# A change to a kernel

A Trainium2 kernel in Tile for eight cores. Each change is traced through the code before it is run; then its result is given, and at the end why.

## The inputs

From the reference program:

~~~python
D_MODEL = 2048
BATCH = 1
SEQ = 512
DEPTH = 1
CHUNK = 64
PLE_DIM = 256
D_MIX = D_MODEL
RET_WIDTH = D_MIX // 2
DIFF_WIDTH = D_MIX - RET_WIDTH
RET_HEADS = 8
RET_DV = RET_WIDTH // RET_HEADS
RET_DK = RET_DV // 2
DIFF_HEADS = 8
DIFF_DV = DIFF_WIDTH // DIFF_HEADS
DIFF_DH = DIFF_DV // 2
Q_BLOCK = 128
ROPE_BASE = 10000.0
EPS = 1e-6
RET_Q_COLS = RET_HEADS * RET_DK
RET_K_COLS = RET_HEADS * RET_DK
RET_V_COLS = RET_WIDTH
RET_G_COLS = RET_WIDTH
DIFF_Q_COLS = DIFF_HEADS * 2 * DIFF_DH
DIFF_K_COLS = DIFF_HEADS * 2 * DIFF_DH
DIFF_V_COLS = DIFF_WIDTH
DIFF_G_COLS = DIFF_WIDTH
D_IN = RET_Q_COLS + RET_K_COLS + RET_V_COLS + RET_G_COLS + DIFF_Q_COLS + DIFF_K_COLS + DIFF_V_COLS + DIFF_G_COLS
kernel_name = 'hybrid_retention_diffattn_layer'
F32 = jnp.float32
_first_inputs = setup_float32
_narrow_inputs = setup_float32
~~~

The reference program's inputs, by name, type and shape, before any split over the cores:

~~~text
x: bfloat16 [1, 512, 2048]
p: bfloat16 [1, 1, 512, 256]
attn_norm: bfloat16 [1, 2048]
w_in: bfloat16 [1, 2048, 7168]
ret_gn: bfloat16 [1, 1024]
diff_qn: bfloat16 [1, 64]
diff_kn: bfloat16 [1, 64]
diff_lq1: bfloat16 [1, 64]
diff_lk1: bfloat16 [1, 64]
diff_lq2: bfloat16 [1, 64]
diff_lk2: bfloat16 [1, 64]
diff_subln: bfloat16 [1, 128]
w_out: bfloat16 [1, 2048, 2048]
ple_norm: bfloat16 [1, 2048]
w_ple_gate: bfloat16 [1, 2048, 2048]
w_ple_proj: bfloat16 [1, 256, 2048]
~~~

## The kernel

This version passes the check below.

~~~python
import math
import random
import numpy as np
import ml_dtypes
import concourse.bass as bass
from concourse import mybir
from concourse.libnrt import PhysicalAddress, get_dma_mask_from_physical, logical_to_physical_core_id
F32 = mybir.dt.float32
BF = mybir.dt.bfloat16
AF = mybir.ActivationFunctionType
OP = mybir.AluOpType
AX = mybir.AxisListType
P = 128
S = 512
D = 2048
NT = S // P
NK = D // P
EPS = 1e-6
LAM_INIT = 0.8 - 0.6 * math.exp(-0.3 * 0)
NEG = -1.0e30
GROUPS = [list(range(8))]
def input_shard_spec():
    return {}
def _rope_pack():
    inv_freq = 10000.0 ** (-np.arange(32, dtype=np.float64) / 32)
    ang = np.arange(S, dtype=np.float64)[None, :] * inv_freq[:, None]
    cos = np.tile(np.cos(ang), (4, 1))
    sin = np.concatenate([np.sin(ang), -np.sin(ang)] * 2, axis=0)
    return np.concatenate([cos, sin], axis=1).astype(np.float32).astype(ml_dtypes.bfloat16)
def _decay_pack():
    out = np.zeros((8, 128, 512), np.float64)
    j = np.arange(128)[:, None]
    i = np.arange(512)[None, :]
    dist = np.abs(i - j)
    keep = (j // 64) <= (i // 64)
    for h in range(8):
        lg = np.log1p(-np.exp2(-5.0 - h))
        out[h] = np.where(keep, np.exp(dist * lg), 0.0) * (64.0 ** -0.5)
    return out.astype(np.float32).astype(ml_dtypes.bfloat16)
I32 = mybir.dt.int32
KAPPA = 2.0 ** -40
SS_MAX = 2.0 ** 48
LAM_MAX = 2.0 ** 92
EXP_MAX = 88.0
class _Sched:
    LAT = 0.15
    def __init__(self):
        self.ops = []
        self.writer = {}
        self.touch = {}
    def op(self, eng, dur, emit, reads=(), writes=(), at=0.0, bias=0.0, holds=(), late=None):
        i = len(self.ops)
        deps = set()
        for n in (*reads, *writes):
            if n in self.writer:
                deps.add(self.writer[n])
        for n in writes:
            self.writer[n] = i
        for n in {*reads, *writes, *holds}:
            if n.startswith("P:"):
                self.touch.setdefault(n, []).append(i)
        engs = eng if isinstance(eng, dict) else {eng: dur}
        self.ops.append(dict(engs=engs, emit=emit, deps=deps, at=at, bias=bias, late=late,
                             ps=sorted(n for n in {*reads, *writes, *holds} if n.startswith("P:"))))
        return i
    def best(self, tries, spread, *args):
        rng = random.Random(1)
        kept = None
        for k in range(tries):
            self.run([0.0 if k == 0 else rng.uniform(0.0, spread) for _ in self.ops], *args)
            end = max(self.fin[i] + o["late"] for i, o in enumerate(self.ops) if o["late"] is not None)
            if kept is None or end < kept[0]:
                kept = end, self.fin, self.order, self.bank_of
        _, self.fin, self.order, self.bank_of = kept
        return self.order
    def run(self, jitter, start, banks_free, pins):
        ops = self.ops
        n = len(ops)
        succ = [[] for _ in range(n)]
        for i, o in enumerate(ops):
            for d in o["deps"]:
                succ[d].append(i)
        tail = [0.0] * n
        for i in reversed(range(n)):
            tail[i] = min(ops[i]["engs"].values()) + max(
                [self.LAT + tail[j] for j in succ[i]], default=0.0) + ops[i]["bias"] + jitter[i]
        free = {}
        fin, eng_of = {}, {}
        self.order, self.bank_of = None, None
        left = {k: len(v) for k, v in self.touch.items()}
        bank_of, bank_at = dict(pins), dict(banks_free)
        bank_live = {p: 0.0 for p in pins}
        todo = set(range(n))
        wait = [len(o["deps"]) for o in ops]
        ready = [i for i in range(n) if wait[i] == 0]
        order = []
        while ready:
            best = {}
            for i in ready:
                o = ops[i]
                new = [p for p in o["ps"] if p not in bank_of]
                bank_t = 0.0
                if new:
                    avail = sorted(t for b, t in bank_at.items())
                    if len(avail) < len(new):
                        continue
                    bank_t = avail[len(new) - 1]
                for e, d in o["engs"].items():
                    t = max(o["at"], bank_t)
                    for k in o["deps"]:
                        same = eng_of[k] == e
                        lat = 0.0 if same and e == "PE" else 0.13 if same else self.LAT
                        if e == "PE" and same and not any(p in ops[k]["ps"] for p in o["ps"]):
                            lat = 0.0
                        t = max(t, fin[k] + lat)
                    t = max(t, free.get(e, start.get(e, start[None])))
                    if len(o["engs"]) > 1:
                        t2 = t + d
                        m = best.get(("alt", i))
                        if m is None or t2 < m[0]:
                            best[("alt", i)] = (t2, t, e)
                    else:
                        best[("one", i)] = (t + d, t, e)
            per = {}
            for (_, i), (f, t, e) in best.items():
                per.setdefault(e, []).append((t, i, f))
            pick = None
            for e, c in per.items():
                t0 = min(t for t, _, _ in c)
                t, i, f = min((x for x in c if x[0] <= t0 + 0.02), key=lambda x: (-tail[x[1]], x[1]))
                if pick is None or t < pick[0]:
                    pick = (t, i, f, e)
            if pick is None:
                self.fin = dict.fromkeys(range(n), 1e9)
                return None
            t, i, f, e = pick
            ready.remove(i)
            todo.discard(i)
            o = ops[i]
            for p in o["ps"]:
                if p not in bank_of:
                    b = min(bank_at, key=lambda x: (bank_at[x], x))
                    del bank_at[b]
                    bank_of[p] = b
                    bank_live[p] = 0.0
                bank_live[p] = max(bank_live[p], f)
                left[p] -= 1
                if left[p] == 0:
                    bank_at[bank_of[p]] = bank_live[p] + 0.1
            fin[i], eng_of[i] = f, e
            free[e] = f
            order.append((t, i, e))
            for j in succ[i]:
                wait[j] -= 1
                if wait[j] == 0:
                    ready.append(j)
        assert not todo
        self.fin = fin
        self.order = sorted(order)
        self.bank_of = bank_of
        return self.order
def kernel(tc, ins, outs):
    nc = tc.nc
    out = outs[0][0]
    x = ins["x"][0]
    w_in = ins["w_in"][0]
    w_out = ins["w_out"][0]
    w_g = ins["w_ple_gate"][0]
    w_p = ins["w_ple_proj"][0]
    p_in = ins["p"][0, 0]
    rope_d = nc.inline_tensor(_rope_pack(), name="krope")
    ident_d = nc.inline_tensor(np.eye(128, dtype=np.float32).astype(ml_dtypes.bfloat16), name="kident")
    decay_d = nc.inline_tensor(_decay_pack(), name="kdecay")
    def after(inst, earlier):
        tc.add_manual_dep(inst.ins, earlier.ins.name,
                          mybir.DependencyInfo(mybir.DependencyClass.NoSync, mybir.DependencyReason.DATA),
                          reason="issue order")
        return inst
    from contextlib import ExitStack
    with ExitStack() as es:
        cp = es.enter_context(tc.sbuf_pool(name="const", bufs=1))
        sqp = es.enter_context(tc.sbuf_pool(name="squares", bufs=6))
        wk = es.enter_context(tc.sbuf_pool(name="work", bufs=3))
        psp = es.enter_context(tc.psum_pool(name="psum", bufs=1))
        count = [0]
        def bank(b, shape, dtype):
            count[0] += 1
            return psp.tile(shape, dtype, name=f"ps{count[0]}", offset=2048 * b)
        mall = [cp.tile([P, 8, 2, P], BF, name=f"mall{t}") for t in range(NT)]
        hall = [cp.tile([P, 9, 129], I32, name=f"hall{t}") for t in range(NT)]
        oall = [cp.tile([P, 8, 256], BF, name=f"oall{t}") for t in range(NT)]
        xr = [cp.tile([P, 2, S], BF, name=f"xr{g}") for g in range(NK // 2)]
        w1 = [cp.tile([P, 3, P], BF, name=f"w1_{k}") for k in range(NK)]
        wqk = [cp.tile([P, 4, 2, 64], BF, name=f"wqk{i}") for i in range(4)]
        wv = [cp.tile([P, n, P], BF, name=f"wv{i}") for i, n in enumerate((4, 4, 8))]
        anorm = cp.tile([P, NK], BF, name="anorm")
        def load_x(g):
            nc.sync.dma_start_transpose(out=xr[g][:], in_=x[:, g * 2 * P:(g + 1) * 2 * P])
        w_seg = w_in.rearrange("(k p) (s c) -> p k s c", p=P, s=7)
        w_qk = w_in[:, 0:1024].rearrange("(k p) (s c) -> p k s c", p=P, s=2)
        def load_w1(k, eng, r):
            eng.dma_start(out=w1[k][:], in_=w_seg[:, k, 3:6, bass.ds(r * P, P)])
        def load_qk(i, eng, r):
            for j in range(2):
                eng.dma_start(out=wqk[i][:, :, j, :], in_=w_qk[:, 4 * i:4 * i + 4, j, bass.ds(r * 64, 64)])
        E = mybir.EngineType
        tab0 = cp.tile([P, 1], F32, name="tab0")
        junkw = cp.tile([P, S], BF, name="junkw")
        def load_v(i, eng, r):
            eng.dma_start(out=wv[i][:], in_=w_seg[:, 4 * i:4 * i + 4, 1, bass.ds(r * P, P)])
        load_x(0)
        with tc.manual_schedule(engines={E.Activation, E.DVE}):
            apid = nc.scalar.partition_id()
            nc.vector.memset(tab0[:], 1.0)
            nc.vector.memset(junkw[:], 0.0)
            load_w1(0, nc.scalar, apid)
            load_w1(1, nc.scalar, apid)
            nc.scalar.activation(tab0[:], tab0[:], AF.Sqrt)
            load_w1(2, nc.scalar, apid)
            load_w1(3, nc.scalar, apid)
            load_qk(0, nc.scalar, apid)
            load_v(0, nc.scalar, apid)
        nc.sync.dma_start_transpose(out=anorm[:], in_=ins["attn_norm"][0].rearrange("(k p) -> k p", p=P))
        load_x(1)
        load_x(2)
        pid = nc.sync.partition_id()
        gpid = nc.gpsimd.partition_id()
        for g in range(2, NK // 2):
            if g > 2:
                load_x(g)
            load_w1(2 * g, nc.sync, pid)
            load_w1(2 * g + 1, nc.sync, pid)
        vecs = cp.tile([22, P], BF, name="vecs")
        ident = cp.tile([P, P], BF, name="ident")
        rot = cp.tile([P, P], BF, name="rot")
        rk = cp.tile([P, S], BF, name="rk")
        nc.gpsimd.memset(rk[64:128, :], 0.0)
        rope = cp.tile([P, 1024], BF, name="rope")
        lq = cp.tile([P, 4, 64], BF, name="lq")
        decay = cp.tile([P, 512], BF, name="decay")
        nc.sync.dma_start(out=wv[2][:], in_=w_seg[:, 8:16, 1, bass.ds(pid * P, P)])
        wgt = [cp.tile([P, 4, 2, P], BF, name=f"wgt{i}") for i in range(4)]
        def load_wgt(i):
            for j, seg in enumerate((2, 6)):
                nc.sync.dma_start(out=wgt[i][:, :, j, :], in_=w_seg[:, 4 * i:4 * i + 4, seg, bass.ds(pid * P, P)])
        load_wgt(0)
        load_wgt(1)
        nc.sync.dma_start(out=rope[:], in_=rope_d[:, :])
        nc.sync.dma_start(out=decay[:], in_=decay_d[bass.ds(pid, 1), :, :].rearrange("a p c -> p (a c)"))
        load_wgt(2)
        load_wgt(3)
        pT = cp.tile([P, 2, S], BF, name="pT")
        nc.sync.dma_start_transpose(out=pT[:], in_=p_in[:, :])
        wpj = cp.tile([P, 2, 256], BF, name="wpj")
        nc.sync.dma_start(
            out=wpj[:], in_=w_p.rearrange("(q p) c -> p q c", p=P)[:, :, bass.ds(pid * 256, 256)])
        wo = cp.tile([P, 2, 8, 256], BF, name="wo")
        nc.sync.dma_start(
            out=wo[:].rearrange("p a r c -> p (a r) c"),
            in_=w_out.rearrange("(q p) c -> p q c", p=P)[:, :, bass.ds(pid * 256, 256)])
        xcol = cp.tile([P, NT, 256], BF, name="xcol")
        nc.sync.dma_start(
            out=xcol[:], in_=x.rearrange("(t p) c -> p t c", p=P)[:, :, bass.ds(pid * 256, 256)])
        wg = cp.tile([P, NK, 256], BF, name="wg")
        nc.sync.dma_start(
            out=wg[:], in_=w_g.rearrange("(q p) c -> p q c", p=P)[:, :, bass.ds(pid * 256, 256)])
        ones = cp.tile([P, 1], BF, name="ones")
        nc.gpsimd.memset(ones[:], 1.0)
        ones2 = cp.tile([P, 2], BF, name="ones2")
        nc.gpsimd.memset(ones2[:], 0.0)
        nc.gpsimd.memset(ones2[0:64, 0:1], 1.0)
        nc.gpsimd.memset(ones2[64:128, 1:2], 1.0)
        mlhs = cp.tile([P, P], BF, name="mlhs")
        nc.gpsimd.memset(mlhs[:], 0.0)
        nc.gpsimd.memset(mlhs[0:1, 0:64], 1.0)
        mrhs = cp.tile([P, 64], BF, name="mrhs")
        nc.gpsimd.memset(mrhs[:], 0.0)
        nc.gpsimd.memset(mrhs[0:1, :], NEG)
        qz = [cp.tile([P, S], BF, name=f"qz{c}") for c in range(2)]
        nc.gpsimd.memset(qz[0][64:128, :], 0.0)
        nc.gpsimd.memset(qz[1][0:64, :], 0.0)
        nc.gpsimd.dma_start(out=vecs[16:17, :], in_=ins["ret_gn"][:, bass.ds(gpid * P, P)])
        nc.gpsimd.dma_start(out=vecs[17:18, :], in_=ins["diff_subln"][:, :])
        nc.gpsimd.dma_start(
            out=vecs[18:20, :], in_=ins["ple_norm"][0, bass.ds(gpid * 256, 256)].rearrange("(k p) -> k p", p=P))
        for c in range(2):
            nc.gpsimd.dma_start(out=vecs[20:21, c * 64:(c + 1) * 64], in_=ins["diff_qn"][:, :])
            nc.gpsimd.dma_start(out=vecs[21:22, c * 64:(c + 1) * 64], in_=ins["diff_kn"][:, :])
        for n, key in enumerate(["diff_lq1", "diff_lq2", "diff_lk1", "diff_lk2"]):
            nc.gpsimd.dma_start(out=lq[:, n, :], in_=ins[key][0:1, :].broadcast_to([P, 64]))
        nc.gpsimd.dma_start(out=ident[:], in_=ident_d[:, :])
        for i in range(4):
            nc.gpsimd.tensor_copy(rot[:, 32 * i:32 * i + 32], ident[:, 32 * (i ^ 1):32 * (i ^ 1) + 32])
        cosT = rope[:, 0:512]
        sinT = rope[:, 512:1024]
        with tc.manual_schedule(engines={E.PE, E.Activation, E.DVE, E.Pool}):
            warm = bank(4, [P, S], F32)
            for _ in range(8):
                nc.tensor.matmul(warm[:], junkw[:, 0:P], junkw[:], start=True, stop=True)
            gcol = cp.tile([P, 22], F32, name="gcol")
            nc.vector.tensor_copy(gcol[:, 0:16], anorm[:])
            xT = [cp.tile([P, S], BF, name=f"xT{k}") for k in range(NK)]
            a_q = bank(0, [P, S], F32)
            a_kv = [bank(1 + i, [P, 2, 2, P], F32) for i in range(2)]
            a_r = bank(3, [P, S], F32)
            a_v = bank(6, [P, NT, P], F32)
            a_s = bank(5, [P, NT], F32)
            def prepare(g):
                for kk in range(2):
                    nc.vector.tensor_scalar(xT[2 * g + kk][:], xr[g][:, kk, :], gcol[:, 2 * g + kk:2 * g + kk + 1], None,
                                            OP.mult)
                sq = [sqp.tile([P, S], BF, name="sq") for _ in range(2)]
                for kk in range(2):
                    nc.scalar.activation(sq[kk][:], xr[g][:, kk, :], AF.Square)
                squares.append(sq)
            def add_squares(g):
                s0, s1 = squares[g]
                nc.vector.tensor_tensor(s0[:], s0[:], s1[:], OP.add)
                for t in range(NT):
                    nc.tensor.matmul(a_s[:, t:t + 1], s0[:, t * P:(t + 1) * P], ones[:],
                                     start=(g == 0 and t == 0), stop=(g == NK // 2 - 1 and t == NT - 1))
            def project_r(k):
                nc.tensor.matmul(a_r[:], wqk[k // 4][:, k % 4, :, :].rearrange("p a c -> p (a c)"), xT[k][:],
                                 start=(k == 0), stop=(k == NK - 1))
            def project_v(k):
                w = wv[2][:, k - 8, :] if k >= 8 else wv[k // 4][:, k % 4, :]
                for t in range(NT):
                    nc.tensor.matmul(a_v[:, t, :], xT[k][:, t * P:(t + 1) * P], w,
                                     start=(k == 0 and t == 0), stop=(k == NK - 1 and t == NT - 1))
            def project1(k):
                nc.tensor.matmul(a_q[:], w1[k][:, 0, :], xT[k][:], start=(k == 0), stop=(k == NK - 1))
                for t in range(NT):
                    nc.tensor.matmul(a_kv[t // 2][:, t % 2, :, :].rearrange("p a c -> p (a c)"),
                                     xT[k][:, t * P:(t + 1) * P],
                                     w1[k][:, 1:3, :].rearrange("p a c -> p (a c)"),
                                     start=(k == 0 and t % 2 == 0), stop=(k == NK - 1 and t % 2 == 1))
            paced = cp.tile([P, NK // 2], BF, name="paced")
            def pace(g):
                nc.gpsimd.tensor_copy(paced[:, g:g + 1], xr[g][:, 0, 0:1])
            pace(2)
            load_qk(1, nc.gpsimd, gpid)
            pace(3)
            load_v(1, nc.gpsimd, gpid)
            pace(4)
            load_qk(2, nc.gpsimd, gpid)
            pace(5)
            load_qk(3, nc.gpsimd, gpid)
            squares = []
            for g in range(NK // 2):
                prepare(g)
                project1(2 * g)
                project1(2 * g + 1)
                if g == 1:
                    for k in range(4):
                        project_r(k)
                elif g == 2:
                    for k in range(4):
                        project_v(k)
                elif g == 3:
                    for k in range(4, 8):
                        project_r(k)
                elif g == 4:
                    for k in range(4, 8):
                        project_v(k)
                if g == 7:
                    add_squares(6)
                    add_squares(7)
                elif g:
                    add_squares(g - 1)
            for k in range(8, NK):
                project_r(k)
        cc = es.enter_context(tc.collective(
            replica_groups=GROUPS, shared_outs=[t_[:] for t_ in (*mall, *hall, *oall)], sems=12))
        sd = _Sched()
        tiles = {}
        def sb(name, shape, dtype):
            if name not in tiles:
                tiles[name] = cp.tile(shape, dtype, name=name)
            return tiles[name]
        def pt(name, shape=(P, S), dtype=F32):
            if name not in tiles:
                tiles[name] = bank(sd.bank_of[name], list(shape), dtype)
            return tiles[name]
        def mm(n, out, lhsT, rhs, start, stop):
            nc.tensor.matmul(out, lhsT, rhs, start=start, stop=stop)
        def PE(cols, emit, r, w, **k):
            return sd.op("PE", cols / 1950.0, emit, r, w, **k)
        def AC(dur, emit, r, w, **k):
            return sd.op("ACT", dur, emit, r, w, **k)
        def VE(dur, emit, r, w, **k):
            return sd.op("DVE", dur, emit, r, w, **k)
        def small(emit, r, w, **k):
            return sd.op("DVE", 0.072, emit, r, w, **k)
        def evac(n, out, src, r, w, scale=None, bf=False, **k):
            a = 0.07 + n / 1200.0 + (0.09 if scale is not None else 0.0)
            d = 0.07 + n / (1920.0 if bf and scale is None else 960.0) + (0.06 if scale is not None else 0.0)
            def emit(e):
                if e == "ACT":
                    if scale is None:
                        nc.scalar.copy(out(), src())
                    else:
                        nc.scalar.activation(out(), src(), AF.Copy, scale=scale())
                elif scale is None:
                    nc.vector.tensor_copy(out(), src())
                else:
                    nc.vector.tensor_scalar(out(), src(), scale(), None, OP.mult)
            return sd.op({"ACT": a, "DVE": d}, 0, emit, r, w, **k)
        T0 = 23.8
        T1 = 25.9
        AT = dict(wv1=24.4, wgt0=26.6, wgt1=28.1, rope=28.8, decay=29.2, lq=20.0, wgt2=30.6, wgt3=32.1, wpj=33.4, wo=36.6,
                  xcol=37.4, wg=40.5)
        PE(30, lambda e: nc.tensor.transpose(pt("P:vec", (P, 22), BF)[:], vecs[0:22, :], ident[0:22, 0:22]), [], ["P:vec"])
        small(lambda e: nc.vector.tensor_scalar(gcol[:, 16:17], pt("P:vec")[:, 16:17], P ** 0.5, None, OP.mult),
              ["P:vec"], ["gc0"])
        small(lambda e: nc.vector.tensor_scalar(gcol[:, 17:18], pt("P:vec")[:, 17:18], P ** 0.5 * (1.0 - LAM_INIT), None,
                                                OP.mult), ["P:vec"], ["gc1"])
        small(lambda e: nc.vector.tensor_copy(gcol[:, 18:20], pt("P:vec")[:, 18:20]), ["P:vec"], ["gc16"])
        small(lambda e: nc.vector.tensor_scalar(gcol[:, 20:21], pt("P:vec")[:, 20:21], 64.0 ** -0.5, None, OP.mult),
              ["P:vec"], ["gc20"])
        small(lambda e: nc.vector.tensor_copy(gcol[:, 21:22], pt("P:vec")[:, 21:22]), ["P:vec"], ["gc21"])
        vtok = cp.tile([P, NT], F32, name="vtok")
        rs = cp.tile([P, NT], F32, name="rs")
        rs2 = cp.tile([P, NT], F32, name="rs2")
        rsk = cp.tile([P, NT], F32, name="rsk")
        epsb = cp.tile([P, NT, 2], F32, name="epsb")
        nc.gpsimd.memset(epsb[:, :, 1], P * EPS * KAPPA * KAPPA)
        mhalf = cp.tile([P, 2], F32, name="mhalf")
        nc.gpsimd.memset(mhalf[:], -0.5)
        epsv64 = cp.tile([P, NT, 2], F32, name="epsv64")
        small(lambda e: nc.vector.tensor_scalar(vtok[:], a_s[:], 1.0 / D, EPS, OP.mult, OP.add), [], ["vtok"], holds=["P:as"])
        AC(0.1, lambda e: nc.scalar.activation(rs[:], vtok[:], AF.Sqrt), ["vtok"], ["rs0"], bias=1.0)
        small(lambda e: nc.vector.reciprocal(rs[:], rs[:]), ["rs0"], ["rs"])
        small(lambda e: nc.vector.tensor_tensor(rs2[:], rs[:], rs[:], OP.mult), ["rs"], ["rs2"])
        small(lambda e: nc.vector.tensor_scalar(rsk[:], rs[:], KAPPA, None, OP.mult), ["rs"], ["rsk"])
        small(lambda e: nc.vector.tensor_scalar(epsb[:, :, 0], vtok[:], P * EPS, None, OP.mult), ["vtok"], ["epsb"])
        for c in range(2):
            small(lambda e, c=c: nc.vector.tensor_scalar(epsv64[:, :, c], vtok[:], 64 * EPS, None, OP.mult),
                  ["vtok"], [f"epsv64{c}"])
        E64 = ["epsv640", "epsv641"]
        dv = cp.tile([P, NT, P], BF, name="dv")
        kn = cp.tile([P, S], BF, name="kn")
        ksq = cp.tile([P, NT, 2, 64], F32, name="ksq")
        kss = cp.tile([P, NT, 2], F32, name="kss")
        kr = cp.tile([P, NT, 2], F32, name="kr")
        kt = cp.tile([P, NT, 2, 64], BF, name="kt")
        for hf in range(2):
            AC(0.27, lambda e, hf=hf: nc.scalar.activation(
                ksq[:, 2 * hf:2 * hf + 2, :, :].rearrange("p t a c -> p t (a c)"), a_kv[hf][:, :, 0, :], AF.Square),
                [f"kv{hf}"], [f"ksq{hf}"], holds=[f"P:kv{hf}"])
        VE(0.6, lambda e: nc.vector.reduce_sum(kss[:], ksq[:], AX.X), ["ksq0", "ksq1"], ["kss0"])
        small(lambda e: nc.vector.tensor_tensor(kss[:], kss[:], epsv64[:], OP.add), ["kss0", *E64], ["kss"])
        AC(0.1, lambda e: nc.scalar.activation(kr[:], kss[:], AF.Sqrt, scale=1.0 / 64), ["kss"], ["kr0", "sq1"])
        VE(0.12, lambda e: nc.vector.reciprocal(kr[:], kr[:]), ["kr0"], ["kr"])
        for hf in range(2):
            sl = slice(2 * hf, 2 * hf + 2)
            VE(0.34, lambda e, hf=hf, sl=sl: nc.vector.tensor_tensor(
                kt[:, sl, :, :], a_kv[hf][:, :, 0, :].rearrange("p t (a c) -> p t a c", a=2),
                kr[:, sl, :].unsqueeze(3).broadcast_to([P, 2, 2, 64]), OP.mult), ["kr"], [f"kt{hf}"], holds=[f"P:kv{hf}"])
            for t in (2 * hf, 2 * hf + 1):
                PE(128, lambda e, t=t: nc.tensor.transpose(
                    pt("P:kT", (P, S), BF)[:, t * P:(t + 1) * P], kt[:, t, :, :].rearrange("p a c -> p (a c)"), ident[:]),
                    [f"kt{hf}"], ["P:kT"])
        evac(512, lambda: kn[:], lambda: pt("P:kT")[:], ["P:kT", "gc21"], ["kn"], scale=lambda: gcol[:, 21:22], bf=True)
        qsq = cp.tile([P, S], BF, name="qsq")
        qss = cp.tile([P, NT, 2], F32, name="qss")
        qr = cp.tile([P, NT, 2], F32, name="qr")
        AC(0.48, lambda e: nc.scalar.activation(qsq[:], a_q[:], AF.Square), [], ["qsq"], holds=["P:aq"])
        for t in range(NT):
            PE(40, lambda e, t=t: nc.tensor.matmul(
                pt("P:qs", (P, NT, 2))[:, t, :], qsq[:, t * P:(t + 1) * P], ones2[:], start=True, stop=True),
                ["qsq"], ["P:qs"])
        small(lambda e: nc.vector.tensor_tensor(qss[:], pt("P:qs")[:], epsv64[:], OP.add), ["P:qs", *E64], ["qss"])
        AC(0.1, lambda e: nc.scalar.activation(qr[:], qss[:], AF.Sqrt, scale=1.0 / 64), ["qss"], ["qr0", "sq2"], bias=2.0)
        VE(0.12, lambda e: nc.vector.reciprocal(qr[:], qr[:]), ["qr0"], ["qr"])
        for c in range(2):
            r = slice(64 * c, 64 * c + 64)
            def qz_emit(e, c=c, r=r):
                if e == "ACT":
                    nc.scalar.activation(qz[c][r, :], a_q[r, :], AF.Copy, scale=gcol[r, 20:21])
                else:
                    nc.vector.tensor_scalar(qz[c][r, :], a_q[r, :], gcol[r, 20:21], None, OP.mult)
            sd.op({"ACT": 0.57, "DVE": 0.66}, 0, qz_emit, ["gc20"], [f"qz{c}"], holds=["P:aq"])
        tab = cp.tile([P, 1], F32, name="tab")
        AC(1.4, lambda e: nc.scalar.activation(tab[:], ones2[:, 0:1], AF.Exp), ["sq1", "sq2", "rs0"], ["tab"], bias=3.0)
        lm = cp.tile([P, 2, 64], F32, name="lm")
        ls = cp.tile([P, 2], F32, name="ls")
        le = cp.tile([P, 2], F32, name="le")
        lamc = cp.tile([P, 1], F32, name="lamc")
        VE(0.2, lambda e: nc.vector.tensor_tensor(lm[:], lq[:, 0:2, :], lq[:, 2:4, :], OP.mult), [], ["lm"], at=AT["lq"])
        VE(0.2, lambda e: nc.vector.reduce_sum(ls[:], lm[:], AX.X), ["lm"], ["ls0"])
        small(lambda e: nc.vector.tensor_scalar(ls[:], ls[:], EXP_MAX, None, OP.min), ["ls0"], ["ls"])
        AC(0.1, lambda e: nc.scalar.activation(le[:], ls[:], AF.Exp), ["ls", "tab"], ["le"])
        small(lambda e: nc.vector.scalar_tensor_tensor(
            lamc[:], le[:, 1:2], -LAM_INIT, le[:, 0:1], OP.add, OP.subtract), ["le"], ["lc0"])
        small(lambda e: nc.vector.tensor_scalar(
            lamc[:], lamc[:], -LAM_MAX, LAM_MAX, OP.max, OP.min), ["lc0"], ["lamc"])
        def scaled(n, out, src, col, r, w, **k):
            def emit(e):
                if e == "ACT":
                    for i in range(n):
                        nc.scalar.activation(out[:, i, :], src[:, i, :], AF.Copy, scale=col[:, i:i + 1])
                else:
                    nc.vector.tensor_tensor(out, src, col.unsqueeze(2).broadcast_to([P, n, P]), OP.mult)
            return sd.op({"ACT": 0.25 * n, "DVE": 0.07 + n * P / 960}, 0, emit, r, w, **k)
        for hf in range(2):
            sl = slice(2 * hf, 2 * hf + 2)
            scaled(2, dv[:, sl, :], a_kv[hf][:, :, 1, :], rsk[:, sl], ["rsk"], [f"dv{2 * hf}", f"dv{2 * hf + 1}"],
                   holds=[f"P:kv{hf}"])
        z = cp.tile([P, S], BF, name="z")
        rA = cp.tile([P, S], BF, name="rA")
        rB = cp.tile([P, S], BF, name="rB")
        evac(512, lambda: z[:], lambda: a_r[:], [], ["z"], at=T1, holds=["P:ar"])
        VE(0.34, lambda e: nc.vector.tensor_tensor(rA[:], z[:], cosT, OP.mult), ["z"], ["rA"], at=AT["rope"])
        VE(0.34, lambda e: nc.vector.tensor_tensor(rB[:], z[:], sinT, OP.mult), ["z"], ["rB"], at=AT["rope"])
        rv = cp.tile([P, NT, P], BF, name="rv")
        for k in range(8, NK):
            PE(512, lambda e, k=k: project_v(k), [], ["rvp"], at=AT["wv1"], holds=["P:av"])
        for hf in range(2):
            sl = slice(2 * hf, 2 * hf + 2)
            scaled(2, rv[:, sl, :], a_v[:, sl, :], rs2[:, sl], ["rvp", "rs2"], [f"rv{2 * hf}", f"rv{2 * hf + 1}"],
                   holds=["P:av"])
        u = [cp.tile([P, 2, P], BF, name=f"u{t}") for t in range(NT)]
        for h in range(2):
            for k in range(0, NK, 2):
                for t in (2 * h, 2 * h + 1):
                    def g_emit(e, k=k, t=t):
                        ps = pt(f"P:g{t // 2}", (P, 2, 2 * P))[:, t % 2, :]
                        for kk in (k, k + 1):
                            nc.tensor.matmul(ps, xT[kk][:, t * P:(t + 1) * P],
                                             wgt[kk // 4][:, kk % 4, :, :].rearrange("p a c -> p (a c)"),
                                             start=(kk == 0 and t % 2 == 0), stop=(kk == NK - 1 and t % 2 == 1))
                    PE(512, g_emit, [], [f"P:g{h}", f"g{h}"], at=AT[f"wgt{k // 4}"], bias=-0.01 * h)
        def silus():
            tab2 = cp.tile([P, 1], F32, name="tab2")
            AC(1.4, lambda e: nc.scalar.activation(tab2[:], ones2[:, 0:1], AF.Silu),
               ["le", *(f"e{t}{c}" for t in range(NT) for c in range(2))], ["tab2"])
            for t in range(NT):
                AC(0.36, lambda e, t=t: nc.scalar.activation(
                    u[t][:].rearrange("p a c -> p (a c)"), pt(f"P:g{t // 2}")[:, t % 2, :], AF.Silu,
                    scale=rs[:, t:t + 1]), [f"g{t // 2}", "rs", "tab2"], [f"u{t}"], holds=[f"P:g{t // 2}"])
        ssm = cp.tile([P, NT, 2], F32, name="ssm")
        def squares_of(t, a, scale):
            def emit(e):
                nc.scalar.activation(wk.tile([P, P], BF, name="j2")[:], pt(f"P:o{a}")[:, t, :], AF.Square,
                                     scale=scale() if scale else 1.0, accum_out=ssm[:, t, a:a + 1])
            AC(0.3, emit, [f"o{a}{t}"], [f"ss{t}{a}"], holds=[f"P:o{a}"])
        rd = []
        for t in range(NT):
            nk = (t + 1) * P
            one = nk <= 256
            names = [f"P:s{t}"] if one else [f"P:s{t}0", f"P:s{t}1"]
            def sc(c, t=t, nk=nk, one=one):
                return (pt(f"P:s{t}", (P, 2, 256))[:, c, 0:nk] if one else pt(f"P:s{t}{c}")[:, 0:nk])
            mx = cp.tile([P, 2], F32, name=f"mx{t}")
            l2 = cp.tile([P, 2], F32, name=f"l2{t}")
            ngm = cp.tile([P, 2], F32, name=f"ngm{t}")
            r2 = cp.tile([P, 2], F32, name=f"r2{t}")
            for c in range(2):
                def s_emit(e, c=c, t=t, nk=nk, one=one, sc=sc):
                    nc.tensor.matmul(sc(c), qz[c][:, t * P:(t + 1) * P], kn[:, 0:nk],
                                     start=(c == 0 or not one), stop=False)
                    nc.tensor.matmul(sc(c)[:, nk - 64:nk], mlhs[:], mrhs[:], start=False, stop=(c == 1 or not one))
                PE(nk + 64, s_emit, [f"qz{c}", "kn"], [names[0 if one else c]])
                if not one:
                    VE(0.07 + nk / 960, lambda e, c=c, mx=mx, sc=sc: nc.vector.reduce_max(mx[:, c:c + 1], sc(c), AX.X),
                       [names[c]], [f"mx{t}{c}"])
            if one:
                VE(0.07 + 2 * nk / 960, lambda e, t=t, nk=nk, mx=mx: nc.vector.reduce_max(
                    mx[:], pt(f"P:s{t}")[:, :, 0:nk], AX.X), names, [f"mx{t}0", f"mx{t}1"])
            small(lambda e, t=t, mx=mx, ngm=ngm: nc.vector.scalar_tensor_tensor(
                ngm[:], mx[:], -1.0, qr[:, t, :], OP.mult, OP.mult), [f"mx{t}0", f"mx{t}1", "qr"], [f"ngm{t}"])
            ee = [lambda t=t, c=c: sb(f"e{t}{c}", [P, (t + 1) * P], BF) for c in range(2)]
            for c in range(2):
                AC(nk / 1200 + 0.33, lambda e, c=c, t=t, sc=sc, ee=ee, ngm=ngm, l2=l2: nc.scalar.activation(
                    ee[c]()[:], sc(c), AF.Exp, bias=ngm[:, c:c + 1], scale=qr[:, t, c:c + 1], accum_out=l2[:, c:c + 1]),
                    [names[0 if one else c], f"ngm{t}", "tab"], [f"e{t}{c}"])
            small(lambda e, r2=r2, l2=l2: nc.vector.reciprocal(r2[:], l2[:]), [f"e{t}0", f"e{t}1"], [f"rl{t}"])
            sl = cp.tile([P, 1], F32, name=f"sl{t}")
            rd.append(r2)
            small(lambda e, r2=r2, l2=l2, sl=sl: nc.vector.scalar_tensor_tensor(
                sl[:], r2[:, 1:2], l2[:, 0:1], lamc[:], OP.mult, OP.mult), [f"rl{t}", "lamc"], [f"sl{t}"])
            a0 = lambda t=t: sb(f"a0{t}", [P, (t + 1) * P], BF)
            VE(0.13 + nk / 960, lambda e, a0=a0, ee=ee, sl=sl: nc.vector.scalar_tensor_tensor(
                a0()[:], ee[1]()[:], sl[:], ee[0]()[:], OP.mult, OP.add), [f"sl{t}", f"e{t}0", f"e{t}1"], [f"a0{t}"])
            for kb in range(t + 1):
                PE(128, lambda e, t=t, kb=kb, a0=a0: nc.tensor.transpose(
                    pt(f"P:t{t}", (P, S), BF)[:, kb * P:(kb + 1) * P], a0()[:, kb * P:(kb + 1) * P], ident[:]),
                    [f"a0{t}"], [f"P:t{t}"])
            ats = lambda t=t: sb(f"at{t}", [P, (t + 1) * P], BF)
            evac(nk, lambda ats=ats: ats()[:], lambda t=t, nk=nk: pt(f"P:t{t}")[:, 0:nk], [f"P:t{t}"], [f"at{t}"], bf=True)
            for kb in range(t + 1):
                PE(128, lambda e, t=t, kb=kb, ats=ats: nc.tensor.matmul(
                    pt("P:o1", (P, NT, P))[:, t, :], ats()[:, kb * P:(kb + 1) * P], dv[:, kb, :],
                    start=(kb == 0), stop=(kb == t)),
                    [f"at{t}", f"dv{kb}"], ["P:o1", f"o1{t}"])
            squares_of(t, 1, lambda r2=r2: r2[:, 0:1])
        silus()
        rz = cp.tile([P, S], BF, name="rz")
        PE(512, lambda e: nc.tensor.matmul(pt("P:rot")[:], rot[:], rB[:], start=True, stop=True), ["rB"], ["P:rot"])
        VE(0.6, lambda e: nc.vector.tensor_tensor(rz[:], pt("P:rot")[:], rA[:], OP.add), ["P:rot", "rA"], ["rz"])
        sd.op({"ACT": 0.5, "DVE": 0.27}, 0, lambda e: (nc.scalar.copy if e == "ACT" else nc.vector.tensor_copy)(
            rk[0:64, :], rz[64:128, :]), ["rz"], ["rk"])
        pts = [cp.tile([P, S - b * P], BF, name=f"pt{b}") for b in range(NT)]
        for b in range(NT):
            n = S - b * P
            PE(n, lambda e, b=b, n=n: nc.tensor.matmul(
                pt(f"P:rs{b}")[:, 0:n], rk[:, b * P:(b + 1) * P], rz[:, b * P:S], start=True, stop=True),
                ["rk"], [f"P:rs{b}"])
            VE(0.07 + n / 960, lambda e, b=b, n=n: nc.vector.tensor_tensor(
                pts[b][:], pt(f"P:rs{b}")[:, 0:n], decay[:, 0:n], OP.mult), [f"P:rs{b}"], [f"pt{b}"], at=AT["decay"])
        for t in range(NT):
            for b in range(t + 1):
                PE(128, lambda e, t=t, b=b: nc.tensor.matmul(
                    pt("P:o0", (P, NT, P))[:, t, :], pts[b][:, (t - b) * P:(t - b + 1) * P], rv[:, b, :],
                    start=(b == 0), stop=(b == t)),
                    [f"pt{b}", f"rv{b}"], ["P:o0", f"o0{t}"])
            squares_of(t, 0, None)
        fns = {}
        for t in range(NT):
            vv = cp.tile([P, 2], F32, name=f"vv{t}")
            fin = cp.tile([P, 1], F32, name=f"fin{t}")
            small(lambda e, vv=vv, t=t: nc.vector.tensor_tensor(vv[:], ssm[:, t, :], epsb[:, t, :], OP.add),
                  [f"ss{t}0", f"ss{t}1", "epsb"], [f"vv{t}"])
            small(lambda e, fin=fin, t=t: nc.vector.tensor_scalar(
                fin[:], ssm[:, t, 1:2], SS_MAX, rd[t][:, 0:1], OP.is_lt, OP.mult), [f"ss{t}1"], [f"fin{t}"])
            sd.op("POOL", 0.68, lambda e, vv=vv: nc.gpsimd.tensor_tensor(vv[:], vv[:], mhalf[:], OP.pow),
                  [f"vv{t}"], [f"pw{t}"])
            small(lambda e, vv=vv, fin=fin: nc.vector.tensor_tensor(vv[:, 1:2], vv[:, 1:2], fin[:], OP.mult),
                  [f"pw{t}", f"fin{t}"], [f"fn{t}"])
            fns[0, t] = (lambda vv=vv: vv[:, 0:1]), f"pw{t}"
            fns[1, t] = (lambda vv=vv: vv[:, 1:2]), f"fn{t}"
        mt = [cp.tile([P, 2, P], BF, name=f"mm{t}") for t in range(NT)]
        ms = [cp.tile([P, 2, P], BF, name=f"ms{t}") for t in range(NT)]
        def send(t, src, emit, slot, out, bias=0.0):
            sd.op("POOL", 0.05, emit, src, [f"trig{slot}"], bias=bias)
            sd.op("DMA", 1.46, lambda e: None, [f"trig{slot}"], [f"sent{slot}"])
            sd.op(f"W{slot}", 0.55, lambda e: None, [f"sent{slot}"], [out])
        for t in range(NT):
            for a in range(2):
                fn_, tok = fns[a, t]
                VE(0.21, lambda e, a=a, t=t, fn_=fn_: nc.vector.scalar_tensor_tensor(
                    mt[t][:, a, :], pt(f"P:o{a}")[:, t, :], fn_(), u[t][:, a, :], OP.mult, OP.mult),
                    [f"o{a}{t}", tok, f"u{t}"], [f"mt{t}{a}"], holds=[f"P:o{a}"])
                PE(128, lambda e, a=a, t=t: nc.tensor.transpose(
                    pt(f"P:m{t}{a}", (P, P), BF)[:], mt[t][:, a, :], ident[:]), [f"mt{t}{a}"], [f"P:m{t}{a}"])
                evac(128, lambda a=a, t=t: ms[t][:, a, :], lambda a=a, t=t: pt(f"P:m{t}{a}")[:],
                     [f"P:m{t}{a}", f"gc{a}"], [f"ms{t}{a}"], scale=lambda a=a: gcol[:, 16 + a:17 + a], bf=True)
            def m_emit(e, t=t):
                cc.remote_dma_broadcast_einops(
                    mall[t][:].rearrange("p r a c -> p r (a c)"), ms[t][:].rearrange("p a c -> p (a c)"),
                    remote_sem=cc.sems[t], repeat="R p f -> S p R f")
                cc.wait_inc(cc.sems[t], 16, acquire=[mall[t][:]])
            send(t, [f"ms{t}0", f"ms{t}1"], m_emit, f"m{t}", f"mall{t}")
        for t in range(NT):
            for a in range(2):
                PE(256, lambda e, a=a, t=t: nc.tensor.matmul(
                    pt(f"P:pp{t // 2}", (P, 2, 256))[:, t % 2, :], pT[:, a, t * P:(t + 1) * P], wpj[:, a, :],
                    start=(a == 0), stop=(a == 1)), [], [f"P:pp{t // 2}", f"pp{t}"], at=AT["wpj"])
        hb = cp.tile([P, NT, 256], BF, name="hb")
        hs = [cp.tile([P, 129], I32, name=f"hs{t}") for t in range(NT)]
        for t in range(NT):
            nc.gpsimd.memset(hall[t][:, 8, 128:129].bitcast(F32), 4.0 * EPS)
        for t in range(NT):
            for q in range(8):
                def b_emit(e, t=t, q=q):
                    for r in (2 * q, 2 * q + 1):
                        a, rr = r // 8, r % 8
                        nc.tensor.matmul(pt(f"P:h{t}", (P, 256))[:], mall[t][:, rr, a, :], wo[:, a, rr, :],
                                         start=(r == 0), stop=(r == 15))
                PE(512, b_emit, [f"mall{t}"], [f"P:h{t}"], at=AT["wo"])
            VE(0.34, lambda e, t=t: nc.vector.tensor_tensor(hb[:, t, :], pt(f"P:h{t}")[:], xcol[:, t, :], OP.add),
               [f"P:h{t}"], [f"hb{t}"], at=AT["xcol"])
            AC(0.4, lambda e, t=t: nc.scalar.activation(
                wk.tile([P, 256], BF, name="j3")[:], hb[:, t, :], AF.Square, scale=2.0 * D ** -0.5,
                accum_out=hs[t][:, 128:129].bitcast(F32)), [f"hb{t}"], [f"part{t}"])
            for c in range(2):
                PE(128, lambda e, t=t, c=c: nc.tensor.transpose(
                    pt(f"P:x{t}{c}", (P, P), BF)[:], hb[:, t, c * P:(c + 1) * P], ident[:]), [f"hb{t}"], [f"P:x{t}{c}"])
                evac(128, lambda t=t, c=c: hs[t][:, c * 64:(c + 1) * 64].bitcast(BF), lambda t=t, c=c: pt(f"P:x{t}{c}")[:],
                     [f"P:x{t}{c}", "gc16"], [f"hs{t}{c}"], scale=lambda c=c: gcol[:, 18 + c:19 + c], bf=True)
            def h_emit(e, t=t):
                cc.remote_dma_broadcast_einops(hall[t][:, 0:8, :], hs[t][:], remote_sem=cc.sems[4 + t],
                                               repeat="R p f -> S p R f")
                cc.wait_inc(cc.sems[4 + t], 16, acquire=[hall[t][:]])
            send(t, [f"part{t}", f"hs{t}0", f"hs{t}1"], h_emit, f"h{t}", f"hall{t}")
        obs = []
        for t in range(NT):
            halves = [(0, 256)] if t < NT - 1 else [(0, 128), (128, 256)]
            for i, (lo, hi) in enumerate(halves):
                for r in range(8):
                    def c_emit(e, t=t, r=r, i=i, lo=lo, hi=hi):
                        for c in range(2):
                            nc.tensor.matmul(pt(f"P:c{t}{i}", (P, hi - lo))[:],
                                             hall[t][:, r, c * 64:(c + 1) * 64].bitcast(BF),
                                             wg[:, r * 2 + c, lo:hi], start=(r == 0 and c == 0), stop=(r == 7 and c == 1))
                    PE(2 * (hi - lo), c_emit, [f"hall{t}"], [f"P:c{t}{i}"], at=AT["wg"], bias=0.01 if i == 0 else 0.0)
            hss = cp.tile([P, 1], F32, name=f"hss{t}")
            small(lambda e, t=t, hss=hss: nc.vector.reduce_sum(
                hss[:], hall[t][:, :, 128:129].bitcast(F32).rearrange("p r a -> p (r a)"), AX.X),
                [f"hall{t}"], [f"hss{t}"])
            sd.op("POOL", 0.52, lambda e, hss=hss: nc.gpsimd.tensor_tensor(hss[:], hss[:], mhalf[:, 0:1], OP.pow),
                  [f"hss{t}"], [f"rh{t}y"])
            y = lambda hss=hss: hss[:]
            tg = cp.tile([P, 256], BF, name=f"tg{t}")
            o1 = cp.tile([P, 256], F32, name=f"o1{t}")
            ob = cp.tile([P, 256], BF, name=f"ob{t}")
            for i, (lo, hi) in enumerate(halves):
                n = hi - lo
                AC(0.15 + n / 1200, lambda e, t=t, y=y, tg=tg, i=i, lo=lo, hi=hi: nc.scalar.activation(
                    tg[:, lo:hi], pt(f"P:c{t}{i}")[:], AF.Tanh, scale=y()),
                   [f"P:c{t}{i}", f"rh{t}y"], [f"tg{t}{i}"])
                VE(0.07 + n / 960, lambda e, t=t, tg=tg, o1=o1, lo=lo, hi=hi: nc.vector.scalar_tensor_tensor(
                    o1[:, lo:hi], tg[:, lo:hi], 1.0, pt(f"P:pp{t // 2}")[:, t % 2, lo:hi], OP.add, OP.mult),
                   [f"tg{t}{i}", f"pp{t}"], [f"o1{t}{i}"], holds=[f"P:pp{t // 2}"])
                VE(0.07 + n / 960, lambda e, t=t, o1=o1, ob=ob, lo=lo, hi=hi: nc.vector.scalar_tensor_tensor(
                    ob[:, lo:hi], o1[:, lo:hi], 0.5, hb[:, t, lo:hi], OP.mult, OP.add),
                   [f"o1{t}{i}"], [f"ob{t}"], bias=2.4 * (NT - 1 - t), late=1.4 * (NT - 1 - t))
            obs.append(ob)
        pins = {"P:aq": 0, "P:kv0": 1, "P:kv1": 2, "P:ar": 3, "P:as": 5, "P:av": 6}
        with tc.manual_schedule(engines={E.PE, E.Activation, E.DVE, E.Pool}):
            for _, i, e in sd.best(60, 1.0, {None: T0, "PE": T1}, {4: T0, 7: T0}, pins):
                sd.ops[i]["emit"](e)
        for arm in tc.SwitchCoreId([E.Pool, E.SP], n=256):
            me = arm.logical % 8
            node = arm.node_id_4
            phys = [logical_to_physical_core_id(arm.logical - me + r, node) for r in range(8)]
            root = PhysicalAddress.from_phys(phys[0], node_id=node)
            masks = [get_dma_mask_from_physical(q, phys[0]) for q in phys]
            for t in range(NT):
                if me:
                    cc.remote_dma(oall[t][:, me, :], obs[t][:], remote_sem=cc.sems[8 + t], pid=root.pnc,
                                  routing_id=root.rid, dma_engine_mask=masks[me])
                else:
                    cc.wait_inc(cc.sems[8 + t], sum(bin(m).count("1") for m in masks[1:]), acquire=[oall[t][:]])
                    nc.sync.dma_start(out=out[t * P:(t + 1) * P, 0:256], in_=obs[t][:])
                    nc.sync.dma_start(out=out[t * P:(t + 1) * P, 256:D],
                                      in_=oall[t][:, 1:8, :].rearrange("p r c -> p (r c)"))
~~~

## The check

Each version is built for the chip and then run in the instruction-level simulator with its race detector on. The run must end, and the outputs must be finite and agree with the reference within bounds. A version can fail by a data race, a semaphore race, a deadlock, NaN or inf, wrong values, a read of memory that it has not written, or a refusal by the build. The simulator fills memory that was never written with NaN and refuses most reads of bytes that still belong to an earlier tile. Tile gives a tile its slot at its first write; tiles of one tag take their slots in the order in which the code first writes them, while other ready work may be reordered; a deadlock over slots is found when the kernel is built.

## Change 1, to the kernel above

~~~diff
--- before.py
+++ after.py
@@ -187,7 +187,7 @@
             count[0] += 1
             return psp.tile(shape, dtype, name=f"ps{count[0]}", offset=2048 * b)
         mall = [cp.tile([P, 8, 2, P], BF, name=f"mall{t}") for t in range(NT)]
-        hall = [cp.tile([P, 9, 129], I32, name=f"hall{t}") for t in range(NT)]
+        hall = [cp.tile([P, 8, 129], I32, name=f"hall{t}") for t in range(NT)]
         oall = [cp.tile([P, 8, 256], BF, name=f"oall{t}") for t in range(NT)]
         xr = [cp.tile([P, 2, S], BF, name=f"xr{g}") for g in range(NK // 2)]
         w1 = [cp.tile([P, 3, P], BF, name=f"w1_{k}") for k in range(NK)]
@@ -659,8 +659,6 @@
         hb = cp.tile([P, NT, 256], BF, name="hb")
         hs = [cp.tile([P, 129], I32, name=f"hs{t}") for t in range(NT)]
         for t in range(NT):
-            nc.gpsimd.memset(hall[t][:, 8, 128:129].bitcast(F32), 4.0 * EPS)
-        for t in range(NT):
             for q in range(8):
                 def b_emit(e, t=t, q=q):
                     for r in (2 * q, 2 * q + 1):
@@ -679,7 +677,7 @@
                 evac(128, lambda t=t, c=c: hs[t][:, c * 64:(c + 1) * 64].bitcast(BF), lambda t=t, c=c: pt(f"P:x{t}{c}")[:],
                      [f"P:x{t}{c}", "gc16"], [f"hs{t}{c}"], scale=lambda c=c: gcol[:, 18 + c:19 + c], bf=True)
             def h_emit(e, t=t):
-                cc.remote_dma_broadcast_einops(hall[t][:, 0:8, :], hs[t][:], remote_sem=cc.sems[4 + t],
+                cc.remote_dma_broadcast_einops(hall[t][:], hs[t][:], remote_sem=cc.sems[4 + t],
                                                repeat="R p f -> S p R f")
                 cc.wait_inc(cc.sems[4 + t], 16, acquire=[hall[t][:]])
             send(t, [f"part{t}", f"hs{t}0", f"hs{t}1"], h_emit, f"h{t}", f"hall{t}")
@@ -698,7 +696,7 @@
             small(lambda e, t=t, hss=hss: nc.vector.reduce_sum(
                 hss[:], hall[t][:, :, 128:129].bitcast(F32).rearrange("p r a -> p (r a)"), AX.X),
                 [f"hall{t}"], [f"hss{t}"])
-            sd.op("POOL", 0.52, lambda e, hss=hss: nc.gpsimd.tensor_tensor(hss[:], hss[:], mhalf[:, 0:1], OP.pow),
+            sd.op("POOL", 0.52, lambda e, hss=hss: nc.gpsimd.tensor_scalar(hss[:], hss[:], 4.0 * EPS, -0.5, OP.add, OP.pow),
                   [f"hss{t}"], [f"rh{t}y"])
             y = lambda hss=hss: hss[:]
             tg = cp.tile([P, 256], BF, name=f"tg{t}")
~~~

### Trace

1. Hunks in order.
 - `hall[t]` shrinks from `[P, 9, 129]` to `[P, 8, 129]` I32, four tiles of the bufs=1 pool `const`.
 - The loop of four `nc.gpsimd.memset(hall[t][:, 8, 128:129].bitcast(F32), 4.0 * EPS)` goes.
 - The broadcast's destination becomes `hall[t][:]` instead of `hall[t][:, 0:8, :]`.
 - The Pool power of `hss` becomes `tensor_scalar(hss[:], hss[:], 4.0 * EPS, -0.5, OP.add, OP.pow)`; `mhalf[:, 0:1]` is no longer read there.
 - No semaphore, PSUM bank or tag is renamed.

2. Do all remaining indices fit eight rows? `c_emit` reads `hall[t][:, r, c * 64:(c + 1) * 64]` with `for r in range(8)`: r=0 gives words 0..63 and 64..127 of row 0, r=4 words 516..643, r=7 words 903..1030. The tile holds 8*129 = 1032 words. The sum reads column 128 of each row: word 128 for row 0, 1031 for row 7. Everything is inside; no line names row 8 any more.

3. Does the broadcast's shape still match? `hs[t]` is `[P, 129]`, the pattern `"R p f -> S p R f"` wants p=128, R=8, f=129. `hall[t][:]` is now `[128, 8, 129]`, the same extents the slice had, with row step 129 unchanged. The partition pitch in the tile alters only through the tile's shape, and all eight cores build the same one. Per partition a tile goes from 4644 to 4128 bytes, so the space demand falls.

4. Who writes each byte before its read? Earlier the ninth word came from the memset; now the reduction `hall[t][:, :, 128:129]` covers rows 0..7 only. Each row r comes from rank r's broadcast. In the source, words 0..127 are written by the two `evac` calls (`hs[t][:, c * 64:(c + 1) * 64].bitcast(BF)`, c=0,1, 128 bf16 = 64 words each), and word 128 by `accum_out=hs[t][:, 128:129].bitcast(F32)`. The send lists `[f"part{t}", f"hs{t}0", f"hs{t}1"]`, so all three precede it. No unwritten word is sent or read.

5. Did the memset also serve as the tile's first write, so that its removal leaves `hall` without a slot or an order? `hall` remains in `shared_outs=[t_[:] for t_ in (*mall, *hall, *oall)]`, and the remote write with `cc.wait_inc(cc.sems[4 + t], 16, acquire=[hall[t][:]])` supplies the local arrival. `mall[t]` has no local write at all: its only writer is the broadcast in `m_emit`, followed by the same form of `wait_inc` and then the matmul reads. The internals of `tc.collective` are not printed, but `hall` now has the same structure as that printed buffer.

6. Are semaphore counts disturbed? `cc.sems[4 + t]`, t=0..3, are indices 4,5,6,7, each with one broadcast and one wait of 16; `mall` uses 0..3 and `oall` 8..11 of `sems=12`. The memset carried no explicit increment, and Tile regenerates its own waits. The acquired region now equals exactly the remotely written region, so matmuls and the reduction both follow the acquire. A removed local writer leaves no other access unpaired.

7. Is the new Pool instruction legal? Operand and output are `hss`, SBUF `[P, 1]` F32, and both scalars are immediates, which the Trainium skill describes as fp32 for Vector instructions. No PSUM is involved, so the rule barring GpSimd from PSUM is met. `pow` already runs on this engine in `tensor_tensor`; whether Pool's two-op `tensor_scalar` takes `pow` the Trainium skill does not say, and this remains the open risk.

8. Is its in-place data ordered? `small(...reduce_sum(hss...))` on DVE writes `[f"hss{t}"]`; the Pool op reads that token and yields `rh{t}y`, and the ACT Tanh reads `y()`. Emission follows those dependencies and Tile adds cross-engine waits. Its own input and output occupy the same partitions, so each Q7 core touches only its own 16. Neighbouring Pool power ops on `vv` use other tiles. `mhalf` is still written and read for `vv`.

9. Is the value the same? Before: sum of eight partials plus 4e-6, to the power -0.5. Now: op0 adds 4e-6 to the sum of eight, op1 raises to -0.5. The order of scalars (`4.0 * EPS, -0.5`) matches (`OP.add, OP.pow`). Only fp32 rounding can differ. The argument is at least 4e-6, so no inf arises. The `sd.op` count, 0.52 duration and tokens are unchanged, so the seeded schedule and bank choice are too.

10. Weighing: the epsilon has moved from a padded row into the power instruction, and each removed piece has its counterpart. The riskiest new access is the whole-tile remote write into `hall[t]`, closed by `acquire=[hall[t][:]]`; the residual doubt is a build refusal of the Pool form. The forecast is a pass.

Verdict before the run: it passes the check (chance of passing: 91 in 100).

### Result

The version was refused by the build.

~~~text
AssertionError: tensor_scalar on nc.gpsimd: op0=add and op1=pow must each be one of bypass, add, subtract, mult, max, min, is_equal, is_gt, is_ge, is_le, is_lt, the Pool engine's TENSOR_SCALAR op set (neuron-cc: NCC_IXCG966 "Instruction engine check failed (Pool)"; a bit-vector op pair is a Vector-engine-only form there, NCC_IBIR766). not_equal and the bit-vector ops run on nc.vector.tensor_scalar; divide, pow, mod and abs_max on neither engine's tensor_scalar
~~~

## Trying a fix

Step 7 left this open: the message refuses `op1=pow` in Pool's `tensor_scalar`; `op0=add` is allowed. VectorE's form lacks `pow` too. The repair returns the power to `tensor_tensor` with `mhalf` and adds `4.0 * EPS` on DVE. No other printed `tensor_scalar` uses `pow`.

~~~diff
--- before.py
+++ after.py
@@ -694,8 +694,9 @@
                     PE(2 * (hi - lo), c_emit, [f"hall{t}"], [f"P:c{t}{i}"], at=AT["wg"], bias=0.01 if i == 0 else 0.0)
             hss = cp.tile([P, 1], F32, name=f"hss{t}")
-            small(lambda e, t=t, hss=hss: nc.vector.reduce_sum(
+            small(lambda e, t=t, hss=hss: (nc.vector.reduce_sum(
                 hss[:], hall[t][:, :, 128:129].bitcast(F32).rearrange("p r a -> p (r a)"), AX.X),
+                nc.vector.tensor_scalar(hss[:], hss[:], 4.0 * EPS, None, OP.add)),
                 [f"hall{t}"], [f"hss{t}"])
-            sd.op("POOL", 0.52, lambda e, hss=hss: nc.gpsimd.tensor_scalar(hss[:], hss[:], 4.0 * EPS, -0.5, OP.add, OP.pow),
+            sd.op("POOL", 0.52, lambda e, hss=hss: nc.gpsimd.tensor_tensor(hss[:], hss[:], mhalf[:, 0:1], OP.pow),
                   [f"hss{t}"], [f"rh{t}y"])
             y = lambda hss=hss: hss[:]
~~~

The Pool instruction is again the form the passing kernel used, and a one-operation `tensor_scalar` on DVE is printed many times. Both DVE instructions stay in one scheduler entry, so the entry count, tokens and bank choice do not move. The added in-place pass over `hss` is ordered by Tile. What remains is a fault the refusal hid, for instance in `hall[t]` without a local write, but `mall[t]` already works that way. A pass is very likely. Chance of passing: 95 in 100.

The patched version passed the check.

The run confirms that the build accepts the patched version, with outputs within bounds; it was not run on a chip. The patch cures the fault: no `tensor_scalar` asks for `pow`, and `hall[t]` keeps eight rows without a memset. It gives up the fusion of add and power in one Pool instruction, and adds one DVE instruction for each `t`, four in all. Adding `4.0 * EPS` by a Pool `tensor_scalar` is another place, untested.

## Why change 1 failed

The rule that decides comes from the message: the two ops of a Pool `tensor_scalar` are each checked against that form's own list, which lacks `pow`, although the engine computes it in `tensor_tensor`. Before the change, the power of `hss` was a `tensor_tensor` against `mhalf[:, 0:1]`, and the epsilon came in through the sum as a ninth word, so no `tensor_scalar` had to take the power.

On a chip. The build refuses this version, so no program exists and nothing reaches a chip.

The trace in hindsight. Step 7 went wrong in its weighing. It asked the right question, whether Pool's two-op `tensor_scalar` takes `pow`, then let the point stand as the open risk, and step 10 forecast a pass. Its support was that `pow` "already runs on this engine in `tensor_tensor`", which is another instruction form. What it took from the Trainium skill on immediates concerned Vector instructions and the dtype of a scalar, not Pool's choice of ops.

The printed code gave a warning: both uses of `OP.pow` in the passing kernel are a Pool `tensor_tensor` against `mhalf`, a tile of -0.5 made only for that use, although -0.5 is a plain constant. This is a hint; the list itself appears only in the message.

Step 9's arithmetic is right about the intended value, but the refused instruction never computes it. The counts in steps 2, 3 and 6 (1032 words, 4644 to 4128 bytes, semaphores 4 to 7) hold. Step 5's reading of `hall` by analogy with `mall` is borne out by the patched version, which has no local write to `hall[t]` and passes.

To carry over. When a change moves an ALU op from `tensor_tensor` to `tensor_scalar` on Pool, check the op against that form's own list; here `pow` is accepted in the first and refused in the second. By the message, VectorE's `tensor_scalar` does not take `pow` either, so moving the instruction there would not help. A constant tile kept where an immediate would seem to do is a reason to suspect such a limit.
